# A change to a kernel

A Trainium2 kernel in raw Bass. Each change is traced through the code before it is run; then its result is given, and at the end why.

## The inputs

From the reference program:

~~~python
D_MODEL = 1024
BATCH = 1
SEQ = 512
DEPTH = 2
S5_WIDTH = D_MODEL // 2
S5_GROUP_CH = 16
S5_GROUPS = S5_WIDTH // S5_GROUP_CH
S5_STATE = 64
LRU_WIDTH = D_MODEL // 2
LRU_BLOCKS = 8
LRU_BLOCK_DIM = LRU_WIDTH // LRU_BLOCKS
CONV_WIDTH = 4
RG_C = 8.0
EVEN_IN = S5_WIDTH + 2 * LRU_WIDTH
EVEN_OUT = S5_WIDTH + LRU_WIDTH
MLA_HEADS = 8
Q_LORA = 384
KV_LORA = 256
NOPE_DIM = 128
ROPE_DIM = 64
V_DIM = 128
QK_DIM = NOPE_DIM + ROPE_DIM
MLA_IN = Q_LORA + KV_LORA + ROPE_DIM
ROPE_THETA = 10000.0
Q_BLOCK = 128
N_GROUPS = 8
EXPERTS_PER_GROUP = 8
N_EXPERTS = N_GROUPS * EXPERTS_PER_GROUP
TOP_K = 2
D_EXPERT = 256
MOE_BLOCK = 128
N_EVEN = (DEPTH + 1) // 2
N_ODD = DEPTH // 2
RMS_EPS = 1e-6
NEG_INF = -1e30
kernel_name = "hybrid_s5_rglru_mla_hmoe"
~~~

The reference program's inputs, by name, type and shape:

~~~text
x: float32 [1, 512, 1024]
positions: int32 [1, 512]
ev_norm: float32 [1, 1024]
ev_w_in: float32 [1, 1024, 1536]
s5_lambda_re: float32 [1, 32, 64]
s5_lambda_im: float32 [1, 32, 64]
s5_log_dt: float32 [1, 32]
s5_b_re: float32 [1, 32, 64, 16]
s5_b_im: float32 [1, 32, 64, 16]
s5_c_re: float32 [1, 32, 16, 64]
s5_c_im: float32 [1, 32, 16, 64]
s5_d: float32 [1, 32, 16]
s5_glu_w: float32 [1, 512, 512]
s5_glu_b: float32 [1, 512]
lru_conv_w: float32 [1, 4, 512]
lru_conv_b: float32 [1, 512]
lru_wa: float32 [1, 8, 64, 64]
lru_ba: float32 [1, 512]
lru_wi: float32 [1, 8, 64, 64]
lru_bi: float32 [1, 512]
lru_lambda: float32 [1, 512]
ev_w_out: float32 [1, 1024, 1024]
od_norm: float32 [1, 1024]
mla_w_in: float32 [1, 1024, 704]
mla_cq_norm: float32 [1, 384]
mla_ckv_norm: float32 [1, 256]
mla_w_uq: float32 [1, 384, 1536]
mla_w_ukv: float32 [1, 256, 2048]
mla_q_norm: float32 [1, 192]
mla_k_norm: float32 [1, 192]
mla_w_o: float32 [1, 1024, 1024]
ffn_norm: float32 [2, 1024]
moe_w_group: float32 [2, 1024, 8]
moe_b_group: float32 [2, 8]
moe_w_expert: float32 [2, 1024, 64]
moe_b_expert: float32 [2, 64]
moe_w1: float32 [2, 64, 1024, 256]
moe_w3: float32 [2, 64, 1024, 256]
moe_w2: float32 [2, 64, 256, 1024]
~~~

## The kernel

This version passes the check below. Parts that the changes do not touch are left out, as marked.

~~~python
import math
import concourse.bass as bass
from concourse import mybir
from contextlib import ExitStack
import numpy as np
F32 = mybir.dt.float32
I32 = mybir.dt.int32
ALU = mybir.AluOpType
ACT = mybir.ActivationFunctionType
AX = mybir.AxisListType
P = 128
D = 1024
T = 512
TC = T // P
KC = D // P
# ... lines 16 to 20 left out
H = 8
QL, KVL, NOPE, ROPE, VD = 384, 256, 128, 64, 128
QK = NOPE + ROPE
MLA_IN = QL + KVL + ROPE
ATT_SCALE = 1.0 / math.sqrt(QK)
NG, EG = 8, 8
NE = NG * EG
# ... lines 28 to 30 left out
ROWS = 4 * CAP
# ... lines 32 to 34 left out
NOROW = 8 * T
# ... lines 36 to 51 left out
ORDER = [0, 1, 6] + [b for i in range(4) for b in (2 + i, 7 + 3 * i, 8 + 3 * i, 9 + 3 * i)]
NP = len(ORDER)
NBLK = NP
TIMES = [(p, r) for p, b in enumerate(ORDER) for _, _, r in strips(b)]
WHEN = {r: t for t, (p, r) in enumerate(TIMES)}
PASS_AT = [p for p, r in TIMES]
C_ID, C_UP, C_ONE, C_ID2, C_MASK = 0, 128, 256, 384, 448
C_T, C_I, C_DESC, C_INVF = 576, 1088, 1120, 1128
C_LATE, C_ROW, C_WIDE, C_ID8, C_PIX = 1160, 1224, 1288, 1352, 1360
C_END = 1361
# ... lines 62 to 81 left out
        np.float32(10000.0), np.arange(0, ROPE, 2, dtype=np.float32) / np.float32(ROPE), dtype=np.float32)
    return c
def hybrid_decoder(nc, a, out):
    ctx = ExitStack()
    with ctx:
        def sb(name, shape, dt=F32):
            return ctx.enter_context(nc.sbuf_tensor(name, shape, dt))
        def sem(name):
            return ctx.enter_context(nc.semaphore(name))
        ring = [sb(f"ring{b}", [P, 3, KC * DE]) for b in range(RING)]
        x = sb("x", [P, TC, D])
        rega = sb("region_a", [P, TC * D])
        regb = sb("region_b", [P, KC * T])
        wbuf = sb("wbuf", [P, 2 * KC * 512])
        gain = sb("gain", [P, D])
        con = sb("con", [P, C_END])
        extra = sb("extra", [P, 4096])
        smalls = sb("smalls", [P, 922])
        scr = sb("scr", [P, 2944])
        blkidx = sb("blkidx", [P, NBLK], I32)
        elist = sb("elist", [1, NE], I32)
        ovi = sb("ovi", [1, OVMAX + 2], I32)
        ps = ctx.enter_context(nc.psum_tensor("ps", [P, 8, 512], F32))
# ... lines 105 to 121 left out
        hrow = [nc.dram_tensor(f"hrow{l}", [T, D], F32, kind="Internal").ap() for l in range(2)]
# ... lines 123 to 127 left out
        s_ssq, s_root = sem("s_ssq"), sem("s_root")
# ... lines 129 to 132 left out
        s_v = sem("s_v")
# ... lines 134 to 139 left out
        def vlink(ins):
            chain["v"] += 1
            ins.then_inc(s_v, 1)
            nc.vector.wait_ge(s_v, chain["v"])
        def glink(ins):
            chain["g"] += 1
            ins.then_inc(s_g, 1)
            nc.gpsimd.wait_ge(s_g, chain["g"])
# ... lines 148 to 151 left out
        V, S, G, TE = nc.vector, nc.scalar, nc.gpsimd, nc.tensor
# ... lines 153 to 159 left out
        def norm_sums(n):
            for c in range(TC):
# ... lines 162 to 164 left out
                S.activation(root[:, c:c + 1], ssq[:, c:c + 1], ACT.Sqrt, bias=eps, scale=1.0 / D)\
                    .then_inc(s_root, 1)
        def norm_scalar(n):
            for c in range(TC):
                S.wait_ge(s_tr, TC * n + c + 1)
                S.activation(hT[:, 0:4, c * P:(c + 1) * P],
                             ps[:, nbank(n, c), :].rearrange("p (k t) -> p k t", k=4), ACT.Copy).then_inc(s_eva, 1)
        def norm_rows(n, c):
            V.wait_ge(s_root, TC * n + c + 1)
# ... lines 174 to 421 left out
        def even_scalar():
            S.wait_ge(s_prm, 1)
            S.activation(s5q[1], s5q[2], ACT.Exp).then_inc(s_pra, 1)
            S.activation(mag4, s5q[2], ACT.Exp, scale=float(LC)).then_inc(s_pra, 1)
# ... lines 426 to 443 left out
            for n in range(2 * MT):
                S.wait_ge(s_s5p, UTE + n + 1)
                S.activation(wb[n // MT][:, (n % MT) * T:(n % MT + 1) * T], ps[:, ((4, 0)[n // MT] + n % MT), :],
                             ACT.Copy).then_inc(s_s5e, 1)
# ... lines 448 to 487 left out
        def lru_out(m):
# ... lines 489 to 491 left out
            S.activation(xT[:, m, 3:3 + T], ps[:, 4 + m, :], ACT.Copy).then_inc(s_pje, 1)
        def tt(o, p, q, op):
            vlink(V.tensor_tensor(o, p, q, op))
        def ts(o, p, s1, op1, s2=None, op2=None):
            if s2 is None:
                vlink(V.tensor_scalar(o, p, s1, None, op1))
            else:
                vlink(V.tensor_scalar(o, p, s1, s2, op1, op2))
# ... lines 500 to 541 left out
        def even_vector():
# ... lines 543 to 595 left out
            for dst, (p1, p2, op) in ((bd[0], (pwr, pwi, ALU.subtract)), (bd[1], (pwi, pwr, ALU.add))):
                for i in range(LC):
                    V.tensor_tensor(bt4[0][:, :, i, :], qr, up(p1, LC - 1 - i), ALU.mult)
                    ins = V.tensor_tensor(bt4[1][:, :, i, :], qi_, up(p2, LC - 1 - i), ALU.mult)
# ... lines 600 to 610 left out
            for b, (p1, p2, sign) in enumerate(((pwr, pwi, 1.0), (pwi, pwr, -1.0))):
                V.tensor_tensor(c1, each_power(cre), each_row(p1), ALU.mult)
                tt(c2, each_power(cim), each_row(p2), ALU.mult)
                for g in range(2):
                    r = slice(64 * g, 64 * g + 64)
                    ins = V.scalar_tensor_tensor(wc[b][r, :, :, 16 * g:16 * g + 16], c1[r, :, :, :], sign, c2[r, :, :, :],
# ... lines 617 to 619 left out
            def conv(m):
# ... lines 621 to 624 left out
                for j in range(3):
                    ins = V.scalar_tensor_tensor(xfT[m], xT[:, m, j:j + T], convw[j][:, m:m + 1], xfT[m],
# ... lines 627 to 683 left out
        def even_gpsimd():
# ... lines 685 to 687 left out
            G.nop().then_inc(s_xpad, 1)
            for b in range(2):
                glink(G.memset(wc[b].rearrange("p s j n -> p (s j n)"), 0.0))
            G.nop().then_inc(s_xpad, 1)
            G.dma_start(lruw, a["p_gate_w"]).then_inc(s_lw, 16)
            G.wait_ge(s_brd, 1)
            G.tensor_copy(b0[0], bd[0][:, :, LC - 1, :])
            glink(G.tensor_copy(b0[1], bd[1][:, :, LC - 1, :]))
            G.nop().then_inc(s_wc, 1)
            G.wait_ge(s_prm, 2)
            glink(G.memset(toep, 0.0))
            G.nop().then_inc(s_wc, 1)
            G.wait_ge(s_pj, MT)
            glink(G.tensor_copy(by_group(dec), mag4[:, :, None].to_broadcast([P, NS5, NC])))
            glink(G.memset(by_group(dec)[:, :, 0:1], 0.0))
            G.nop().then_inc(s_wc, 1)
            G.wait_ge(s_con, 16)
            G.wait_ge(s_par, 16 * NPAR)
            glink(G.tensor_tensor(eye32, id2[:, 0:32], id2[:, 32:64], ALU.add))
            dg = ct5[1].rearrange("p s j h -> p (s j h)")[:, 0:512].rearrange("p (s n) -> p s n", s=NS5)
            glink(G.tensor_tensor(dg, eye32[:, None, :].to_broadcast([P, NS5, 32]),
                                  dskip[:, :, None].to_broadcast([P, NS5, 32]), ALU.mult))
            G.wait_ge(s_te, 4 * LC)
            for i in range(LC):
                r = slice(32 * i, 32 * i + 32)
                ins = G.tensor_tensor(toep[r, :, 32 * i:32 * i + 32], toep[r, :, 32 * i:32 * i + 32], dg[r, :, :], ALU.add)
            glink(ins)
            G.nop().then_inc(s_wc, 1)
            for m in range(MT):
                G.wait_ge(s_lr, m + 1)
                G.wait_ge(s_pje, MT + m + 1)
                G.tensor_tensor(gT[:, m, :], iT[:, m, :], gT[:, m, :], ALU.mult).then_inc(s_yb, 1)
        HW = MLA_IN // 2
        win = [v.rearrange("p (k n) -> p k n", k=KC) for v in (r2[:, 0:KC * HW], wbuf[:, 4608:4608 + KC * HW])]
        wuq = wbuf[:, 0:3 * H * QK].rearrange("p (k n) -> p k n", k=3)
        wukv = regb[:, :].rearrange("p (k n) -> p k n", k=2)
        vbuf = rega[:, :].rearrange("p (c n) -> p c n", c=TC)
# ... lines 725 to 730 left out
        rows = [r1[:, 2560:6144], r3[:, 0:3584]]
        qif = [r[:, 0:H * QK] for r in rows]
        kif = [r[:, 1536:1536 + H * NOPE] for r in rows]
        qi = [r.rearrange("p (h d) -> p h d", h=H) for r in qif]
        ki = [r.rearrange("p (h d) -> p h d", h=H) for r in kif]
        rp = [r[:, 2560:3584].rearrange("p (h d) -> p h d", h=2 * H) for r in rows]
        sq = extra[:, 0:1536]
        cbuf = extra[:, 1536:1536 + MLA_IN]
        pr = [r3[:, 4096 + i * 512:4608 + i * 512] for i in range(4)] + [sq[:, i * 512:(i + 1) * 512] for i in range(2)]
        pT = [extra[:, 2240 + i * 512:2752 + i * 512] for i in range(3)] + [sq[:, 1024:1536]]
        SBANK = (0, 1, 2, 7)
        kro = extra[:, 3776:4032].rearrange("p (c d) -> p c d", c=TC)
        half = ROPE // 2
        rt = [cbuf[:, i * 256:(i + 1) * 256].rearrange("p (h d) -> p h d", h=H) for i in range(2)]
        scl, nscl = extra[:, 4032:4064], extra[:, 4064:4096]
# ... lines 746 to 753 left out
        css, croot, crs = small(2), small(2), small(2)
        hss, hroot, hrs, krss = small(16), small(16), small(16), small(1)
        mx, nb, rs, ri = small(3), small(3), small(3), small(3)
        s_pos = sem("s_pos")
        s_ang, s_rsn = sem("s_ang"), sem("s_rsn")
        s_win, s_ukv = sem("s_win"), sem("s_ukv")
        s_c = sem("s_c")
        s_cr = sem("s_cr")
        s_cn = sem("s_cn")
        s_ct = sem("s_ct")
        s_cte = sem("s_cte")
# ... lines 765 to 787 left out
        def copied(u):
            return s_qa, u + 1
        def odd_tensor():
            for c in range(TC):
                if c == 0:
                    TE.wait_ge(s_win, 48)
                for n in range(2):
                    for k in range(KC):
                        last = TE.matmul(ps[:, 4 * n + c, 0:HW], hT[:, k, c * P:(c + 1) * P], win[n][:, k, :],
                                         start=k == 0, stop=k == KC - 1)
                last.then_inc(s_c, 1)
                if c:
                    odd_ctrans(c - 1)
            for u, (kind, c, n) in enumerate(UNITS):
                if u == 0:
                    TE.wait_ge(s_cte, 2)
                if u == 3:
                    odd_ctrans(TC - 1)
                    TE.wait_ge(s_ukv, 16)
                if u in (4, 6):
                    TE.wait_ge(s_cte, u // 2 + 1)
# ... lines 809 to 812 left out
                if kind == "q":
                    for k in range(3):
                        last = TE.matmul(bank, cT[:, k, cc], wuq[:, k, n * 512:(n + 1) * 512],
# ... lines 816 to 878 left out
        def odd_scalar():
# ... lines 880 to 903 left out
            for u, (kind, c, n) in enumerate(UNITS):
                bank = ps[:, UBANK[u % 8], :]
                S.wait_ge(s_q, u + 1)
                if kind == "q":
                    if c >= 2 and n == 0:
                        S.wait_ge(s_q, unit("t", c - 2, 5) + 1)
                    S.activation(qif[c % 2][:, n * 512:(n + 1) * 512], bank, ACT.Copy).then_inc(s_qa, 1)
# ... lines 911 to 933 left out
                if n < 2:
                    S.activation(qTn[:, 4 * n:4 * n + 4, cc], src, ACT.Copy, scale=gnq).then_inc(s_qa, 1)
                elif n in (3, 4):
                    S.activation(kTn[:, 4 * (n - 3):4 * (n - 3) + 4, cc], src, ACT.Copy, scale=gnk).then_inc(s_qa, 1)
                else:
                    S.activation((qTr, kTr)[n // 3][:, :, cc], src, ACT.Copy).then_inc(s_qa, 1)
                if n == 1 and c + 1 < TC:
                    keys_root(c + 1)
            for n in range(H * TC + 4):
# ... lines 943 to 950 left out
                if m >= 0:
# ... lines 952 to 955 left out
                    S.activation(pT[m % 4][:, 0:nk], ps[:, 3 + m % 2, 0:nk], ACT.Copy).then_inc(s_pte, 1)
        def odd_vector():
# ... lines 958 to 993 left out
            for c in range(TC):
# ... lines 995 to 1006 left out
                def turn(t):
                    return t[:, c:c + 1, :].to_broadcast([P, H, half])
                t1, t2 = q_[:, :, NOPE:NOPE + half], q_[:, :, NOPE + half:QK]
                f1, f2 = p_[:, 0:8, 0:half], p_[:, 0:8, half:ROPE]
                V.tensor_tensor(rt[0], t2, turn(qss), ALU.mult)
                V.tensor_tensor(rt[1], t1, turn(qcs), ALU.mult)
                V.tensor_tensor(f1, t1, turn(qcc), ALU.mult)
                tt(f2, t2, turn(qsc), ALU.mult)
# ... lines 1015 to 1017 left out
                vlink(V.reduce_sum(hss[:, 8:16], sq[:, 0:H * NOPE].rearrange("p (h d) -> p h d", h=H), AX.X))
# ... lines 1019 to 1023 left out
                vlink(V.reciprocal(hrs, hroot))
# ... lines 1025 to 1030 left out
            for n in range(H * TC + 7):
                if n < H * TC:
# ... lines 1033 to 1037 left out
                    vlink(V.reduce_max(mx[:, b:b + 1], bank[:, 0:nk], AX.X))
# ... lines 1039 to 1042 left out
                if 0 <= m < H * TC:
                    b = m % 3
                    V.wait_ge(s_ex, m + 1)
                    vlink(V.reciprocal(ri[:, b:b + 1], rs[:, b:b + 1]))
# ... lines 1047 to 1059 left out
        R, R2 = scr[:, 0:1024], scr[:, 1024:2048]
        t8e = R2[:, 192:224].rearrange("p (c g) -> p c g", c=TC)
        s8 = R2[:, 224:256].rearrange("p (c g) -> p c g", c=TC)
        j8 = R2[:, 256:320].rearrange("p (j c e) -> p j c e", j=2, c=TC)
        u8 = R2[:, 320:352].rearrange("p (c e) -> p c e", c=TC)
        oh = R2[:, 352:384].rearrange("p (c g) -> p c g", c=TC)
        t8 = R2[:, 384:416].rearrange("p (c g) -> p c g", c=TC)
        eg = R2[:, 416:448].rearrange("p (c g) -> p c g", c=TC)
        o1 = R2[:, 448:480].rearrange("p (c g) -> p c g", c=TC)
        o2 = R2[:, 480:512].rearrange("p (c g) -> p c g", c=TC)
        o12 = R2[:, 448:512].rearrange("p (j c e) -> p j c e", j=2, c=TC)
        e1, e2, e3 = R2[:, 0:64], R2[:, 64:128], R2[:, 128:192]
        mm = R2[:, 512:768].rearrange("p (c e) -> p c e", c=TC)
        wk = R2[:, 768:1024].rearrange("p (c e) -> p c e", c=TC)
        eqt = R2[0:NE, 768:768 + NE]
        ovb, ovs = scr[:, 2048:2112], scr[:, 2112:2176]
        turn_of, wide = scr[:, 2176:2240], scr[:, 2240:2304]
        cnts = scr[:, 2304:2368]
        tokf, gatef = scr[:, 2368:2368 + NBLK], scr[:, 2400:2400 + NBLK]
        hid = scr[:, 2432:2432 + DE]
        hidT = scr[:, 2688:2688 + FC * ROWS].rearrange("p (f s) -> p f s", f=FC)
        ovw = R2[0:1, :].rearrange("p (i e) -> p i e", i=16)
        gmx, v1, v2, pg, g12, tm, vd = small(4), small(4), small(4), small(4), small(8), small(4), small(4)
# ... lines 1083 to 1087 left out
        xtr = regb[:, 0:KC * ROWS].rearrange("p (k s) -> p k s", k=KC)
        xin = [regb[:, 1024:2048], R]
        back = regb[:, 2048:2560].rearrange("p (c t) -> p c t", c=TC)
        yo = regb[:, 3072:4096]
# ... lines 1092 to 1098 stand in the diff
        xxtr = R[:, 512:1024].rearrange("p (k s) -> p k s", k=KC)
        xback = R2[0:XR, 0:512].rearrange("p (c t) -> p c t", c=TC)
        xtmp = R2[:, 512:768].rearrange("p (c s) -> p c s", c=TC)
        xtmp2 = R2[:, 768:1024].rearrange("p (c s) -> p c s", c=TC)
        xhid = R2[0:XR, 512:768]
# ... lines 1104 to 1115 stand in the diff
        s_lg = sem("s_lg")
        s_gu = sem("s_gu")
# ... lines 1118 to 1120 left out
        s_hst = sem("s_hst")
        s_oh0, s_fr, s_fre = sem("s_oh0"), sem("s_fr"), sem("s_fre")
        s_hot, s_tab, s_dst = sem("s_hot"), sem("s_tab"), sem("s_dst")
        s_ec, s_er, s_el = sem("s_ec"), sem("s_er"), sem("s_el")
        s_xi = [sem(f"s_xi{j}") for j in range(2)]
        s_xtp, s_xte = sem("s_xtp"), sem("s_xte")
        s_up, s_si, s_ac = sem("s_up"), sem("s_si"), sem("s_ac")
        s_ht, s_hte = sem("s_ht"), sem("s_hte")
        s_sel = sem("s_sel")
        s_dn, s_ye = sem("s_dn"), sem("s_ye")
        s_cb, s_ca = sem("s_cb"), sem("s_ca")
# ... lines 1132 to 1138 stand in the diff
            for _ in range(n):
                TE.matmul(ps[:, 7, :], ident, tcount, start=True, stop=True)
        def route_tensor(l):
# ... lines 1142 to 1161 left out
            keep_clock(5)
            TE.wait_ge(s_rt, l + 1)
            rk = ps[:, 4, 0:TC * NE]
            TE.matmul(rk, tri, mm[:, :, :], start=True, stop=False)
            for b in range(TC - 1):
                last = TE.matmul(rk[:, (b + 1) * NE:TC * NE], ones, mm[:, b:b + 1, :].to_broadcast([P, TC - 1 - b, NE]),
                                 start=False, stop=b == TC - 2)
            last.then_inc(s_rc, 1)
# ... lines 1170 to 1190 stand in the diff
            tt(t8, t8, con[:, C_DESC:C_DESC + 8][:, None, :].to_broadcast([P, TC, 8]), ALU.mult)
            vlink(V.reduce_max(tm, t8, AX.X))
            tt(oneh, t8, tm[:, :, None].to_broadcast([P, TC, 8]), ALU.is_equal)
        def of_choice(out, src):
            ohb = oh[:, :, :, None].to_broadcast([P, TC, NG, EG])
            tt(wk[:, :, :].rearrange("p c (g e) -> p c g e", g=NG), src, ohb, ALU.mult)
            vlink(V.reduce_sum(u8, wk[:, :, :].rearrange("p c (g e) -> p c e g", g=NG), AX.X))
            tt(j8, o12, u8[:, None, :, :].to_broadcast([P, 2, TC, EG]), ALU.mult)
            vlink(V.reduce_sum(out, j8.rearrange("p j c e -> p (j c) e"), AX.X))
        def by_expert(v):
            return v.rearrange("p (g e) -> p g e", g=NG)[:, None, :, :].to_broadcast([P, TC, NG, EG])
        def route_vector(l):
# ... lines 1203 to 1210 left out
            vlink(V.reduce_sum(eg, w4.rearrange("p c g e -> p c e g"), AX.X))
# ... lines 1212 to 1216 left out
               s8[:, :, None, :].to_broadcast([P, TC, NG, EG]), ALU.mult)
            V.nop().then_inc(s_rt, 1)
# ... lines 1219 to 1225 stand in the diff
            for c in range(TC):
                for e in range(2):
                    ins = V.tensor_scalar(oh0[:, c, 64 * e:64 * (e + 1)], tcount[:, 0:64], rk01[:, c, e:e + 1],
                                          mm[:, c, e:e + 1], ALU.is_equal, ALU.mult)
                ins.then_inc(s_oh0, 1)
            of_choice(rk8, rk.rearrange("p c (g e) -> p c g e", g=NG))
# ... lines 1232 to 1241 stand in the diff
            vlink(V.tensor_tensor_scan(e2, ones[:, 0:NE], e1, 0.0, ALU.mult, ALU.add))
            ts(hn, e2[:, NE - 1:NE], -(STATIC - 1.0), ALU.add)
            stt(e3, e2, 2.0, tcount[:, 0:NE], ALU.mult, ALU.subtract)
            stt(e3, e3, hn, e1, ALU.subtract, ALU.mult)
            stt(e1, e2, e2[:, NE - 1:NE], late, ALU.subtract, ALU.mult)
            tt(e3, e3, e1, ALU.subtract)
            tt(turn_of, e3, tcount[:, 0:NE], ALU.add)
            stt(wide, turn_of, STATIC + HEAVY - 0.5, two, ALU.is_lt, ALU.mult)
            ts(e1, turn_of, float(STATIC + HEAVY), ALU.min, 32.0, ALU.mult)
            stt(e1, turn_of, 32.0, e1, ALU.mult, ALU.add)
            ts(e2, turn_of, STATIC + HEAVY - 0.5, ALU.is_gt, 64.0, ALU.mult)
            tt(e1, e1, e2, ALU.add)
            tt(e1, e1, row, ALU.add)
# ... lines 1255 to 1260 stand in the diff
            stt(dest8, wide8, -8192.0, code8, ALU.mult, ALU.add)
            tt(dest8, dest8, rk8, ALU.add)
            tt(dest8, dest8, far8, ALU.add)
            ts(blk8, dest8, 1.0 / ROWS, ALU.mult, -(ROWS - 1) / (2.0 * ROWS), ALU.add)
            ts(blk8, blk8, ROUND, ALU.add)
            ts(blk8, blk8, -ROUND, ALU.add)
# ... lines 1267 to 1273 stand in the diff
            V.wait_ge(s_re, 2 * l + 2)
            vlink(V.reduce_sum(pg, t8e, AX.X))
            vlink(V.reciprocal(pg, pg))
            ts(v2, v1, 1.0, ALU.add)
# ... lines 1278 to 1297 stand in the diff
            if q:
                V.wait_ge(s_cb, 8 * n)
            V.tensor_scalar(back.rearrange("p c t -> p (c t)"), tcount, tokf[:, b:b + 1], gatef[:, b:b + 1],
                            ALU.is_equal, ALU.mult).then_inc(s_sel, 1)
        def extra_places(l):
# ... lines 1303 to 1307 left out
            vlink(V.tensor_tensor_scan(ovs, ones[:, 0:NE], ovb, 0.0, ALU.mult, ALU.add))
            tt(ovb, ovs, ovb, ALU.subtract)
            of_choice(ov8, by_expert(ovb))
            stt(ov8, ov8, float(CAP), over8, ALU.mult, ALU.add)
            stt(ovd, ov8, -float(CAP), far8, ALU.add, ALU.add)
            ts(ovd, ovd, -FAR, ALU.add)
        def extra_counts(l):
            for i in range(2):
                tt(ovw[:, :, :], ovs[0:1, None, :].to_broadcast([1, 16, NE]),
                   con[0:1, C_I + 16 * i:C_I + 16 * (i + 1)][:, :, None].to_broadcast([1, 16, NE]), ALU.is_le)
                vlink(V.reduce_sum(ovf[0:1, 16 * i:16 * (i + 1)], ovw[:, :, :], AX.X))
            ts(ovf[0:1, 0:32], ovf[0:1, 0:32], float(NE - 1), ALU.min)
            ts(ovf[0:1, 32:33], ovs[0:1, NE - 1:NE], 0.5, ALU.mult, 0.25, ALU.add)
            ts(ovf[0:1, 32:33], ovf[0:1, 32:33], ROUND, ALU.add)
            ts(ovf[0:1, 32:33], ovf[0:1, 32:33], -ROUND, ALU.add)
            vlink(V.tensor_copy(ovi[0:1, :], ovf[0:1, :]))
            V.nop().then_inc(s_ov, 1)
        def route_scalar(l):
# ... lines 1326 to 1333 stand in the diff
            return xin[j].rearrange("p (q k) -> p k q", k=KC)[:, k, :]
        def up_weights(b, k):
            return w13[b].rearrange("p a (k f) -> p k a f", k=KC)[:, k, :, :]
# ... lines 1337 to 1339 left out
        def gather(n):
            l, q = n // NP, n % NP
            if q > 1:
                G.wait_ge(s_xtp, 2 * (n - 1))
            b = ORDER[q]
# ... lines 1345 to 1350 stand in the diff
                gather(NP * l + q)
        def te_rows(n):
            l, q = n // NP, n % NP
            if q:
# ... lines 1355 to 1375 stand in the diff
            TE.wait_ge(s_ac, n + 1)
            if n:
# ... lines 1378 to 1381 left out
        def te_down(n):
            l, q = n // NP, n % NP
            TE.wait_ge(s_hte, n + 1)
            for r, t in strip_slots(q):
                TE.wait_ge(s_w2[t % SLOTS], 16 * turn(l, t))
            if n:
                TE.wait_ge(s_ca, 8 * n)
            for nh in range(2):
                for f in range(FC):
                    at = f * D + nh * 512
                    for r, t in strip_slots(q):
                        last = TE.matmul(ps[r, 6 + nh, :], hidT[:, f, r], w2[t % SLOTS][:, at:at + 512],
                                         start=f == 0, stop=f == FC - 1)
                last.then_inc(s_dn, 1)
        def te_combine(n):
            TE.wait_ge(s_ye, 2 * n + 2)
            TE.wait_ge(s_sel, n + 1)
            for i in range(8):
                if 8 * n + i > 3:
                    TE.wait_ge(s_ca, 8 * n + i - 3)
                TE.matmul(ps[:, SUMS[i % 4], :], back[:, i // 2, :], yo[:, (i % 2) * 512:(i % 2 + 1) * 512],
# ... lines 1403 to 1424 stand in the diff
                S.activation(xtr[:, 4:8, :].rearrange("p k s -> p (k s)"), ps[:, 1, :], ACT.Copy).then_inc(s_xte, 1)
            def gate(n):
                S.wait_ge(s_up, n + 1)
# ... lines 1428 to 1430 left out
            def yout(n):
# ... lines 1432 to 1434 left out
                S.activation(yo[:, 512:1024], ps[:, 7, :], ACT.Copy).then_inc(s_ye, 1)
            rows(NP * l)
# ... lines 1437 to 1445 stand in the diff
            V.wait_ge(s_cb, 8 * n + i + 1)
            xs = x[:, i // 2, (i % 2) * 512:(i % 2 + 1) * 512]
            V.tensor_tensor(xs, ps[:, SUMS[i % 4], :], xs, ALU.add).then_inc(s_ca, 1)
        def moe_vector(l):
            def rows(n):
                V.wait_ge(s_xtp, 2 * n + 1)
                if n:
                    V.wait_ge(s_up, n)
                V.tensor_copy(xtr[:, 0:4, :].rearrange("p k s -> p (k s)"), ps[:, 0, :]).then_inc(s_xte, 1)
# ... lines 1455 to 1467 left out
            def all_added(n):
                if n:
                    V.wait_ge(s_ca, 8 * n)
                for c in range(TC):
                    added(n, 2 * c)
# ... lines 1473 to 1492 stand in the diff
                    extra_counts(l)
                if q >= NP - 2:
                    all_added(n)
                if q == NP - 2:
# ... lines 1497 to 1501 left out
        def up_weights_load(b, w, e, s):
            for n, name in enumerate(("moe_w1", "moe_w3")):
                src = a[name][w][bass.ds(e, 1), :, :].rearrange("a (p k) f -> p (a k f)", k=KC)
                nc.sync.dma_start(w13[b][:, n, :], src).then_inc(s, 16)
        def down_weights_load(b, w, e, s):
# ... lines 1507 to 1513 stand in the diff
            SP = nc.sync
            SP.wait_ge(s_el, l + 1)
            for q in range(NP):
                todo = []
                for t in range(STATIC, NE):
                    if PASS_AT[t] == q:
                        r = TIMES[t][1]
# ... lines 1521 to 1528 stand in the diff
        OG, OT, OX, OUP, OSI, OAC, OHT, OHE, ODN, OYE = range(1, 11)
        STEPS = 18
        OVPAIR = (OVMAX + 1) // 2
        def overflow(eng, l):
            eng.wait_ge(s_ov, l + 1)
            return eng.value_load(ovi[0:1, 32:33], min_val=0, max_val=OVPAIR)
        def extra_blocks(eng, l, nov, body):
            n = NP * l + NP - 2
            with eng.If(0 < nov):
# ... lines 1538 to 1543 stand in the diff
        def extra_tensor(l, nov):
            st = s_ostep[l]
            def body(i):
# ... lines 1547 to 1557 left out
                TE.wait_ge(s_ow[l], 96 * (i + 1))
                TE.sem_inc(s_gate4, 1)
# ... lines 1560 to 1566 stand in the diff
                TE.sem_inc(s_gate4, 1)
                for f in range(FC):
# ... lines 1569 to 1572 left out
                for nh in range(2):
                    for f in range(FC):
                        for g in range(2):
                            r = slice(CAP * g, CAP * (g + 1))
                            at = f * D + nh * 512
                            last = TE.matmul(ps[r, 6 + nh, :], xhidT[:, f, r], w2[4 + g][:, at:at + 512],
                                             start=f == 0, stop=f == FC - 1)
                last.then_inc(st, 1)
                for c in range(TC):
                    TE.wait_ge(st, STEPS * i + OYE + 2 * c)
                    TE.sem_inc(s_gate4, 1)
                    for nh in range(2):
                        last = TE.matmul(ps[:, 6 + nh, :], xback[:, c, :], xyo[:, nh * 512:(nh + 1) * 512],
# ... lines 1586 to 1596 left out
        def extra_vector(l, nov):
            st = s_ostep[l]
            def body(i):
# ... lines 1600 to 1604 left out
                xlink(l, V.tensor_tensor(xhotg, xhot, each(g12, 0), ALU.mult), i, 2)
                xlink(l, V.tensor_tensor(xtmp2, xtmp, each(g12, 1), ALU.mult), i, 3)
                xlink(l, V.tensor_tensor(xhotg, xhotg, xtmp2, ALU.add), i, 4)
                xlink(l, V.tensor_tensor(xhot, xhot, xtmp, ALU.add), i, 5)
                xlink(l, V.tensor_scalar(ovd, ovd, -float(XR), None, ALU.add), i, 6)
                V.nop().then_inc(st, 1)
                V.wait_ge(st, STEPS * i + OT)
                for b in range(2):
                    V.tensor_copy(xxtr[:, 4 * b:4 * b + 4, :],
# ... lines 1614 to 1630 left out
        def extra_sync(l):
            SP = nc.sync
# ... lines 1633 to 1643 stand in the diff
        NPAR = 2
        block = ctx.enter_context(nc.Block())
        @block.sync
        def _(sp):
            for c in range(TC):
                sp.dma_start(x[:, c, :], a["x"][c * P:(c + 1) * P, :]).then_inc(s_x[c], 16)
                if c == 0:
                    sp.dma_start(con[:, 0:P], a["p_const"][:, 0:P]).then_inc(s_id, 16)
            wv = a["ev_w_in"].rearrange("(p k) n -> p k n", k=KC)
            sp.dma_start(wcol[0], wv[:, :, 0:512]).then_inc(s_ev_x[0], 16)
            sp.dma_start(con[:, P:C_END], a["p_const"][:, P:C_END]).then_inc(s_con, 16)
            sp.dma_start(wcol[1], wv[:, :, 512:1024]).then_inc(s_ev_x[1], 16)
            sp.wait_ge(s_s5p, LC)
            sp.dma_start(wcol[0], wv[:, :, 1024:1536]).then_inc(s_ev_x[2], 16)
            wo = a["ev_w_out"].rearrange("(k p) n -> p k n", p=P)
            sp.wait_ge(s_pj, 2 * MT)
            sp.dma_start(glu, a["p_glu_w"]).then_inc(s_gw, 16)
            sp.wait_ge(s_cy, MT)
            for n in range(2):
                sp.dma_start(wout0[n], wo[:, :, n * 512:(n + 1) * 512]).then_inc(s_wb[n], 16)
            sp.wait_ge(s_yb, MT)
# ... lines 1665 to 1668 left out
            sp.wait_ge(s_op, 8)
# ... lines 1670 to 1672 left out
            down_load(0, 5)
            moe_sync(0)
# ... lines 1675 to 1684 stand in the diff
            wo = a["mla_w_o"].rearrange("(k p) n -> p k n", p=P)
            for n in range(2):
                sp.dma_start(wout[n], wo[:, :, n * 512:(n + 1) * 512]).then_inc(s_wb[n], 16)
            sp.wait_ge(s_sc, H * TC)
# ... lines 1689 to 1693 left out
            sp.wait_ge(s_op, 9)
            up_load(1, 5)
            sp.wait_ge(s_op, 16)
# ... lines 1697 to 1701 left out
            sp.wait_ge(s_out, 16 * TC)
# ... lines 1703 to 1737 left out
        def _(act):
# ... lines 1739 to 1746 left out
            for l in range(2):
                norm_scalar(1 + 2 * l)
                for c in range(TC):
                    act.wait_ge(s_h, TC * (2 * l + 1) + c + 1)
                    act.dma_start(hrow[l][c * P:(c + 1) * P, :], h[:, c, :]).then_inc(s_hst, 16)
                route_scalar(l)
                moe_scalar(l)
                if l:
                    for c in range(TC):
                        act.wait_ge(s_ca, 8 * (2 * NP - 1) + 2 * c + 2)
# ... lines 1757 to 1839 left out
~~~

## The check

Each version is built for the chip and then run in the instruction-level simulator with its race detector on. The run must end, and the outputs must be finite and agree with the reference within bounds. A version can fail by a data race, a semaphore race, a deadlock, NaN or inf, wrong values, a read of memory that it has not written, or a refusal by the build. The simulator fills memory that was never written with NaN and refuses most reads of bytes that still belong to an earlier tile.

## Change 1, to the kernel above

~~~diff
--- before.py
+++ after.py
@@ -1092,7 +1092,7 @@
         hot_s = regb[:, 2048:3072].rearrange("p (j s) -> p j s", j=8)
         oh0 = regb[:, 3072:3584].rearrange("p (c s) -> p c s", c=TC)
         hot_b = regb[:, 3584:3584 + 8 * NBLK].rearrange("p (j b) -> p j b", j=8)
-        hot_v = [regb[:, 3744 + 160 * i:3744 + 160 * i + 8 * NBLK].rearrange("p (j b) -> p j b", j=8) for i in range(2)]
+        hot_v = regb[:, 3744:3744 + 16 * NBLK].rearrange("p (j i b) -> p j i b", j=8, i=2)
         XR = 2 * CAP
         xhot = R[:, 0:TC * XR].rearrange("p (c s) -> p c s", c=TC)
         xhotg = R[:, 256:256 + TC * XR].rearrange("p (c s) -> p c s", c=TC)
@@ -1104,12 +1104,19 @@
         xhidT = R2[:, 768:768 + FC * XR].rearrange("p (f s) -> p f s", f=FC)
         xyo = regb[0:XR, 3072:4096]
         w13 = [ring[b][:, 0:2, :] for b in range(RING)]
-        w13 += [v.rearrange("p (a n) -> p a n", a=2) for v in (wbuf[:, 0:4096], extra[:, :])]
+        w13 += [v.rearrange("p (a n) -> p a n", a=2) for v in (wbuf[:, 0:4096], extra[:, :], rega[:, :])]
         w2 = [ring[b][:, 2, :] for b in range(RING)] + [wbuf[:, 4096:6144], wbuf[:, 6144:8192]]
         SLOTS = len(w2)
         TURNS = [len(range(b, NE, SLOTS)) for b in range(SLOTS)]
+        UP_LAST = 56
+        UP_SLOT = [t % 7 if t < UP_LAST else (t - UP_LAST) % 6 for t in range(NE)]
+        UP_TURNS = [UP_SLOT.count(b) for b in range(7)]
         def turn(l, t):
             return TURNS[t % SLOTS] * l + t // SLOTS + 1
+        def up_turn(l, t):
+            return UP_TURNS[UP_SLOT[t]] * l + UP_SLOT[:t + 1].count(UP_SLOT[t])
+        def up_before(t):
+            return max(u for u in range(t) if UP_SLOT[u] == UP_SLOT[t])
         def strip_slots(q):
             return [(slice(at, at + n), WHEN[r]) for at, n, r in strips(ORDER[q])]
         s_rw = sem("s_rw")
@@ -1132,7 +1139,8 @@
         s_ov = sem("s_ov")
         s_ow = [sem(f"s_ow{l}") for l in range(2)]
         s_ostep = [sem(f"s_ostep{l}") for l in range(2)]
-        s_w13 = [sem(f"s_w13{b}") for b in range(SLOTS)]
+        s_w13 = [sem(f"s_w13{b}") for b in range(SLOTS + 1)]
+        s_hb = [sem(f"s_hb{l}") for l in range(2)]
         s_w2 = [sem(f"s_w2{b}") for b in range(SLOTS)]
         s_gate, s_gate4 = sem("s_gate"), sem("s_gate4")
         def keep_clock(n):
@@ -1170,21 +1178,19 @@
             for b in range(TC):
                 last = TE.matmul(ps[:, 5, 0:NE], ones, mm[:, b, :], start=b == 0, stop=b == TC - 1)
             last.then_inc(s_rc, 1)
-            keep_clock(1)
-            for c in range(TC):
-                TE.wait_ge(s_oh0, TC * l + c + 1)
-                for nh in range(2):
+            for nh in range(2):
+                for c in range(TC):
+                    TE.wait_ge(s_oh0, TC * l + c + 1)
                     last = TE.matmul(ps[:, 2 + nh, :], oh0[:, c, :], h[:, c, nh * 512:(nh + 1) * 512],
                                      start=c == 0, stop=c == TC - 1)
-            last.then_inc(s_fr, 1)
-        def places_tensor(l):
-            for i in range(2):
-                TE.wait_ge(s_hot, 2 * l + i + 1)
-                for j in range(8):
-                    last = TE.matmul(ps[:, 6 - i, 0:NBLK], hot_s[:, j, :], hot_v[i][:, j, :], start=j == 0, stop=j == 7)
-                last.then_inc(s_tab, 1)
+                last.then_inc(s_fr, 1)
             TE.wait_ge(s_ec, l + 1)
             TE.matmul(ps[0:1, 7, 0:NE], ecol[0:NE, :], ident[0:NE, 0:NE], start=True, stop=True).then_inc(s_er, 1)
+        def places_tensor(l):
+            TE.wait_ge(s_hot, l + 1)
+            for j in range(8):
+                last = TE.matmul(ps[:, 3, 0:2 * NBLK], hot_s[:, j, :], hot_v[:, j, :, :], start=j == 0, stop=j == 7)
+            last.then_inc(s_tab, 1)
         def first_max(oneh, val, best):
             vlink(V.reduce_max(best, val, AX.X))
             tt(t8, val, best[:, :, None].to_broadcast([P, TC, 8]), ALU.is_equal)
@@ -1219,7 +1225,6 @@
             tt(t8, gl, gmx[:, :, None].to_broadcast([P, TC, 8]), ALU.subtract)
             tt(vd, v2, v1, ALU.subtract)
             V.nop().then_inc(s_gu, 1)
-            vlink(V.memset(xin[1], 0.0))
             rk = ps[:, 4, 0:TC * NE].rearrange("p (c e) -> p c e", c=TC)
             V.wait_ge(s_rc, 2 * l + 1)
             vlink(V.tensor_copy(rk01, rk[:, :, 0:2]))
@@ -1232,10 +1237,8 @@
             V.wait_ge(s_rc, 2 * l + 2)
             vlink(V.tensor_copy(cnts, ps[:, 5, 0:NE]))
             turns(l)
+            expert_list(l)
             places(l)
-            gates(l)
-            gated_places(l)
-            expert_list(l)
         def turns(l):
             late, row, two = (con[:, i:i + NE] for i in (C_LATE, C_ROW, C_WIDE))
             stt(e1, cnts, CAP + 0.5, late, ALU.is_gt, ALU.mult)
@@ -1255,6 +1258,9 @@
             stt(e1, wide, 8192.0, e1, ALU.mult, ALU.add)
         def places(l):
             of_choice(code8, by_expert(e1))
+            V.wait_ge(s_er, l + 1)
+            V.tensor_copy(elist[:, :], ps[0:1, 7, 0:NE]).then_inc(s_el, 1)
+            gates(l)
             ts(wide8, code8, 8191.5, ALU.is_gt)
             stt(over8, wide8, -float(CAP), rk8, ALU.mult, ALU.add)
             ts(far8, over8, CAP - 0.5, ALU.is_gt, FAR, ALU.mult)
@@ -1267,7 +1273,8 @@
             stt(dest8, blk8, -float(ROWS), dest8, ALU.mult, ALU.add)
             tt(hot_b, tcount[:, None, 0:NBLK].to_broadcast([P, 8, NBLK]),
                blk8[:, :, None].to_broadcast([P, 8, NBLK]), ALU.is_equal)
-            tt(hot_v[0], hot_b, con[:, C_ID8:C_ID8 + 8][:, :, None].to_broadcast([P, 8, NBLK]), ALU.mult)
+            tt(hot_v[:, :, 0, :], hot_b, con[:, C_ID8:C_ID8 + 8][:, :, None].to_broadcast([P, 8, NBLK]), ALU.mult)
+            tt(hot_v[:, :, 1, :], hot_b, g12[:, :, None].to_broadcast([P, 8, NBLK]), ALU.mult)
             V.tensor_tensor(hot_s, tcount[:, None, 0:ROWS].to_broadcast([P, 8, ROWS]),
                             dest8[:, :, None].to_broadcast([P, 8, ROWS]), ALU.is_equal).then_inc(s_hot, 1)
         def gates(l):
@@ -1278,20 +1285,16 @@
             vlink(V.reciprocal(v2, v2))
             tt(g12[:, 0:4], pg, v2, ALU.mult)
             tt(g12[:, 4:8], g12[:, 0:4], v1, ALU.mult)
-        def gated_places(l):
-            V.tensor_tensor(hot_v[1], hot_b, g12[:, :, None].to_broadcast([P, 8, NBLK]), ALU.mult).then_inc(s_hot, 1)
         def expert_list(l):
             ts(eqt, turn_of[0:NE, :], con[0:NE, C_PIX:C_PIX + 1], ALU.is_equal)
             tt(eqt, eqt, tcount[0:NE, 0:NE], ALU.mult)
             V.reduce_sum(ecol[0:NE, :], eqt, AX.X).then_inc(s_ec, 1)
+        def index_vector(l):
+            V.wait_ge(s_tab, l + 1)
+            V.tensor_scalar(blkidx[:, :], ps[:, 3, 0:NBLK], float(NOROW), None, ALU.add).then_inc(s_dst, 1)
         def tables_vector(l):
-            V.wait_ge(s_tab, 2 * l + 1)
-            V.tensor_scalar(blkidx[:, :], ps[:, 6, 0:NBLK], float(NOROW), None, ALU.add).then_inc(s_dst, 1)
-            ts(tokf, ps[:, 6, 0:NBLK], float(NOROW), ALU.add)
-            V.wait_ge(s_tab, 2 * l + 2)
-            vlink(V.tensor_copy(gatef, ps[:, 5, 0:NBLK]))
-            V.wait_ge(s_er, l + 1)
-            V.tensor_copy(elist[:, :], ps[0:1, 7, 0:NE]).then_inc(s_el, 1)
+            ts(tokf, ps[:, 3, 0:NBLK], float(NOROW), ALU.add)
+            vlink(V.tensor_copy(gatef, ps[:, 3, NBLK:2 * NBLK]))
         def pick(n):
             q = n % NP
             b = ORDER[q]
@@ -1326,8 +1329,9 @@
             S.wait_ge(s_gu, l + 1)
             S.activation(t8e, t8, ACT.Exp).then_inc(s_re, 1)
             S.activation(v1, vd, ACT.Exp).then_inc(s_re, 1)
-            S.wait_ge(s_fr, l + 1)
-            S.activation(xin[0], ps[:, 2:4, :].rearrange("p b n -> p (b n)"), ACT.Copy).then_inc(s_fre, 1)
+            for nh in range(2):
+                S.wait_ge(s_fr, 2 * l + nh + 1)
+                S.activation(xin[0][:, nh * 512:(nh + 1) * 512], ps[:, 2 + nh, :], ACT.Copy).then_inc(s_fre, 1)
         def h_block(c, k):
             return h[:, c, :].rearrange("p (q k) -> p k q", k=KC)[:, k, :]
         def xin_block(j, k):
@@ -1345,6 +1349,8 @@
             G.indirect_dma_start(xin[q % 2], None, hrow[l], bass.IndirectOffsetOnAxis(ap=blkidx[:, b:b + 1], axis=0),
                                  bounds_check=T - 1, oob_is_err=False).then_inc(s_xi[q % 2], 16)
         def moe_gpsimd(l):
+            G.wait_ge(s_root, TC * (2 * l + 2))
+            glink(G.memset(xin[1], 0.0))
             G.wait_ge(s_hst, 64 * l + 64)
             G.wait_ge(s_dst, l + 1)
             for q in range(1, NP):
@@ -1355,21 +1361,23 @@
                 TE.wait_ge(s_xi[q % 2], 16 * (NP // 2 * l + (q + 1) // 2))
                 TE.wait_ge(s_xte, 2 * n)
             else:
-                TE.wait_ge(s_fre, l + 1)
+                TE.wait_ge(s_fre, 2 * l + 2)
             for k in range(KC):
                 last = TE.transpose(ps[:, k // 4, (k % 4) * ROWS:(k % 4 + 1) * ROWS], xin_block(q % 2, k), ident)
                 if k % 4 == 3:
                     last.then_inc(s_xtp, 1)
         def te_up(n):
             l, q = n // NP, n % NP
-            TE.wait_ge(s_xte, 2 * n + 2)
+            TE.wait_ge(s_xte, 2 * n + (2 if q else 1))
             for r, t in strip_slots(q):
-                TE.wait_ge(s_w13[t % SLOTS], 32 * turn(l, t))
+                TE.wait_ge(s_w13[UP_SLOT[t]], 32 * up_turn(l, t))
             if q:
                 TE.wait_ge(s_ac, n)
             for k in range(KC):
+                if k == 4:
+                    TE.wait_ge(s_xte, 2 * n + 2)
                 for r, t in strip_slots(q):
-                    last = TE.matmul(ps[r, 2, :], xtr[:, k, r], up_weights(t % SLOTS, k),
+                    last = TE.matmul(ps[r, 2, :], xtr[:, k, r], up_weights(UP_SLOT[t], k),
                                      start=k == 0, stop=k == KC - 1)
             last.then_inc(s_up, 1)
         def te_hidden(n):
@@ -1403,22 +1411,30 @@
                           start=True, stop=True).then_inc(s_cb, 1)
         def moe_tensor(l):
             te_rows(NP * l)
-            places_tensor(l)
             for q in range(NP):
                 n = NP * l + q
                 te_up(n)
+                if q == 0:
+                    places_tensor(l)
                 if 0 < q < NP - 1:
                     te_combine(n - 1)
-                if q < NP - 1:
+                if 0 < q < NP - 1:
                     te_rows(n + 1)
                 te_hidden(n)
                 te_down(n)
+                if q == 0:
+                    te_rows(n + 1)
                 if q >= NP - 2:
                     te_combine(n)
                 if q == NP - 2:
                     extra_tensor(l, overflow(TE, l))
         def moe_scalar(l):
             def rows(n):
+                if n % NP == 0:
+                    S.wait_ge(s_xtp, 2 * n + 1)
+                    if n:
+                        S.wait_ge(s_up, n)
+                    S.activation(xtr[:, 0:4, :].rearrange("p k s -> p (k s)"), ps[:, 0, :], ACT.Copy).then_inc(s_xte, 1)
                 S.wait_ge(s_xtp, 2 * n + 2)
                 if n:
                     S.wait_ge(s_up, n)
@@ -1437,9 +1453,11 @@
             for q in range(NP):
                 n = NP * l + q
                 gate(n)
-                if q < NP - 1:
+                if 0 < q < NP - 1:
                     rows(n + 1)
                 yout(n)
+                if q == 0:
+                    rows(n + 1)
                 if q == NP - 2:
                     extra_scalar(l, overflow(S, l))
         def added(n, i):
@@ -1473,20 +1491,21 @@
                     added(n, 2 * c + 1)
                     if n == NP - 1 and c:
                         norm_rows(2, c - 1)
-            rows(NP * l)
-            tables_vector(l)
-            pick(NP * l)
             for q in range(NP):
                 n = NP * l + q
                 gated(n)
+                if q == 0:
+                    index_vector(l)
                 if 0 < q < NP - 1:
                     all_added(n - 1)
-                if q < NP - 1:
                     rows(n + 1)
                 hidden(n)
+                if q == 0:
+                    tables_vector(l)
                 yout(n)
-                if 0 < q:
-                    pick(n)
+                if q == 0:
+                    rows(n + 1)
+                pick(n)
                 if q == 0:
                     extra_places(l)
                 if q == 1:
@@ -1507,7 +1526,7 @@
             src = a["moe_w2"][w][bass.ds(e, 1), :, :].rearrange("a (p k) f -> p (a k f)", k=FC)
             nc.sync.dma_start(w2[b], src).then_inc(s, 16)
         def up_load(l, e):
-            up_weights_load(e % SLOTS, l, e, s_w13[e % SLOTS])
+            up_weights_load(UP_SLOT[e], l, e, s_w13[UP_SLOT[e]])
         def down_load(l, e):
             down_weights_load(e % SLOTS, l, e, s_w2[e % SLOTS])
         def moe_sync(l):
@@ -1521,8 +1540,12 @@
                         e = SP.value_load(elist[0:1, r:r + 1], min_val=0, max_val=NE - 1)
                         todo.append((t, e))
                 for t, e in todo:
-                    SP.wait_ge(s_up, NP * l + PASS_AT[t - SLOTS] + 1)
-                    up_weights_load(t % SLOTS, l, e, s_w13[t % SLOTS])
+                    if t == 6:
+                        SP.wait_ge(s_fr, 2 * l + 2)
+                        SP.wait_ge(s_hst, 64 * l + 64)
+                    else:
+                        SP.wait_ge(s_up, NP * l + PASS_AT[up_before(t)] + 1)
+                    up_weights_load(UP_SLOT[t], l, e, s_w13[UP_SLOT[t]])
                 for t, e in todo:
                     SP.wait_ge(s_dn, 2 * (NP * l + PASS_AT[t - SLOTS]) + 2)
                     down_weights_load(t % SLOTS, l, e, s_w2[t % SLOTS])
@@ -1538,6 +1561,7 @@
                 if eng is TE:
                     eng.wait_ge(s_xte, 2 * n + 4)
                     eng.wait_ge(s_ca, 8 * n + 8)
+                    eng.wait_ge(s_hb[l], 16)
                 with eng.Fori(0, OVPAIR) as i:
                     with eng.If(i < nov):
                         body(i)
@@ -1560,7 +1584,7 @@
                 for k in range(KC):
                     for g in range(2):
                         r = slice(CAP * g, CAP * (g + 1))
-                        last = TE.matmul(ps[r, 2, :], xxtr[:, k, r], up_weights(4 + g, k),
+                        last = TE.matmul(ps[r, 2, :], xxtr[:, k, r], up_weights(2 + g, k),
                                          start=k == 0, stop=k == KC - 1)
                 last.then_inc(st, 1)
                 TE.wait_ge(st, STEPS * i + OAC)
@@ -1633,11 +1657,12 @@
             nov = overflow(SP, l)
             with SP.If(0 < nov):
                 SP.wait_ge(s_dn, 2 * (NP * l + NP - 2) + 2)
+                SP.dma_start(h, hrow[l].rearrange("(c p) d -> p c d", p=P)).then_inc(s_hb[l], 16)
                 with SP.Fori(0, OVPAIR) as i:
                     with SP.If(i < nov):
                         for g in range(2):
                             e = SP.value_load(ovi[0:1, bass.ds(2 * i + g, 1)], min_val=0, max_val=NE - 1)
-                            up_weights_load(4 + g, l, e, s_ow[l])
+                            up_weights_load(2 + g, l, e, s_ow[l])
                             down_weights_load(4 + g, l, e, s_ow[l])
                         SP.wait_ge(s_ostep[l], STEPS * (i + 1))
                         SP.sem_inc(s_gate, 1)
@@ -1675,10 +1700,10 @@
             extra_sync(0)
             wv = a["mla_w_in"].rearrange("(p k) n -> p k n", k=KC)
             sp.wait_ge(s_dn, 2 * (NP - 1))
-            sp.dma_start(wuq, a["mla_w_uq"].rearrange("(k p) n -> p k n", p=P)).then_inc(s_win, 16)
+            sp.dma_start(win[0], wv[:, :, 0:HW]).then_inc(s_win, 16)
             sp.dma_start(win[1], wv[:, :, HW:2 * HW]).then_inc(s_win, 16)
             sp.wait_ge(s_up, NP)
-            sp.dma_start(win[0], wv[:, :, 0:HW]).then_inc(s_win, 16)
+            sp.dma_start(wuq, a["mla_w_uq"].rearrange("(k p) n -> p k n", p=P)).then_inc(s_win, 16)
             sp.wait_ge(s_c, TC)
             sp.dma_start(wukv, a["mla_w_ukv"].rearrange("(k p) n -> p k n", p=P)).then_inc(s_ukv, 16)
             sp.wait_ge(s_q, unit("kv", TC - 1, 3) + 1)
~~~

### Trace

1. Diff, in order.
- `hot_v` becomes one view, regb 3744 onward, `[P,8,2,NBLK]`.
- `w13` gains slot 6 = `rega`. `UP_SLOT`, `UP_TURNS`, `up_turn` and `up_before` are new, as are a seventh `s_w13` and `s_hb`.
- `route_tensor`: `keep_clock(1)` goes, the first-row matmuls run per half and increment `s_fr` twice, and the expert row to bank 7 moves here. `places_tensor` is one product into bank 3.
- `route_vector`: the `xin[1]` memset leaves Vector. `expert_list` moves ahead of `places`; the `elist` copy and `gates` move into `places`.
- `route_scalar`: two copies to `xin[0]`, two `s_fre`.
- `moe_gpsimd`: `s_root` wait, then memset of `xin[1]`.
- `te_rows`, `te_up` and the `moe_*` loops: pass 0 reordered.
- SP: slot 6 waits, extra blocks in up slots 2 and 3, `h` reloaded, `win[0]` and `wuq` exchanged.

2. View sizes. NP = 3 + 16 = 19. `hot_b` ends at 3584 + 152 = 3736. `hot_v` ends at 3744 + 304 = 4048, below 4096. The matmul moves 38 columns into bank 3 columns 0:38. In bounds.

3. Slot arithmetic. `ROWS = 4 * CAP` and `turn_of` has 64 entries. Six wide blocks of 2 strips and 13 of 4 give 12 + 52 = 64; the `strips` body is left out, but the total fits. Pass 0 then has t 0,1; pass 2 has 4..7; pass 16 has 52..55; pass 17 has 56..59; pass 18 has 60..63. Up slots: t=6 gives 6, t=7 gives 0, t=55 gives 6, t=56..59 give 0..3, t=60..63 give 4,5,0,1. `UP_TURNS` is [10,10,9,9,9,9,8]. The layer 1 wait for t=0 is 32*(10+1), equal to ten loads plus one. Counts agree.

4. Can SP deadlock on the up loads? t=62 waits for the up of t=56, pass 17. Pass 17's up and down loads were issued one trip earlier, so TE reaches it. t=60 waits on t=53, pass 16. In the down loop t=62 waits on pass 17's down, which TE does before the extra blocks. No cycle there.

5. Extra blocks use up slots 2,3 and down slots 4,5. Pass 18 uses up 4,5,0,1 and down 60%6..63%6 = 0..3. These are disjoint, and `SP.wait_ge(s_dn, 2 * (NP * l + NP - 2) + 2)` puts the loads after pass 17.

6. `win[0]` goes to `r2[:, 0:2816]`, by its name ring 2, whose last normal up reader is t=58 in pass 17. `s_dn >= 2*(NP-1)` covers it. `wuq` covers wbuf 0:4608, including up slot 4, which t=60 reads in pass 18; it now follows `sp.wait_ge(s_up, NP)`. TE still waits for 48. The exchange holds.

7. Slot 6 against `h`. t=6 waits `s_fr` 2l+2 and `s_hst` 64l+64: both matmul halves and all four stores of `h` are done. The reload of `h` follows pass 17, after t=55, and TE waits `s_hb` before the extra body. The stores to `hrow` were awaited by the same SP queue. Closed by those waits.

8. Expert list. `eqt` is R2 768:832, inside `wk` 768:1024. `V.reduce_sum(ecol...)` is unlinked, and `of_choice` next writes `wk`. This is a write after a read on one engine. The Trainium skill's VectorE page says the next op starts when the pipe empties, and warns only of read-after-write. The older operation has consumed its input, so this gives no concrete failure. `s_er` comes after the first-row matmuls, whose `s_oh0` increments Vector issued earlier, so Vector's wait there ends.

9. Bank 3. TE writes it in `places_tensor` after `te_rows(0)` waited `s_fre` 2l+2, so Scalar has read the old half. `tables_vector` reads it after `hidden(0)`. The bank of `te_hidden` and the value of `SUMS` are in left-out lines. `te_combine(0)` needs `s_sel`, incremented by `pick(0)` after the reads. Only `te_hidden` stays undecided.

10. Pass 0 order. TE does up 0, places, hidden, down, rows 1. Vector does gated, index, hidden, tables, yout, rows 1, pick, then `extra_places`. Scalar does gate, yout, rows 1. Each wait has an earlier producer: `s_dst` after `s_tab`, then the gather and `s_xi[1]`, then rows 1. `yo` overlaps `hot_v`, but yout follows `s_dn`, after places. `back` overlaps `hot_s`, but `pick` follows `s_tab`.

11. The moved memset. `xin[1]` is regb 1024:2048. The old write stood on Vector after the logits had been processed (`gl` minus `gmx`, then `s_gu`), hence after TE's router products. In `moe_gpsimd` the new one has only `G.wait_ge(s_root, TC * (2 * l + 2))` ahead of it. Which accesses of these bytes follow the fourth root? The roots come from `norm_sums`. After root c, Vector's `norm_rows` makes the row, TE transposes it, and Scalar in `norm_scalar(1 + 2l)` writes `hT[:, 0:4, c*P:(c+1)*P]` after `s_tr`.

12. Where is `hT`? Its definition is left out. It needs KC*T = 4096 columns, exactly regb's declaration `[P, KC * T]`; rega has the shape of `h`. In the odd layer `wukv = regb` is loaded only after `sp.wait_ge(s_c, TC)`, the signal of the last matmul reading `hT`, while `win` occupies r2 and wbuf and `cbuf` occupies extra. The printed lines point to `hT` being regb. Its k = 2,3 are then columns 1024:2048, exactly `xin[1]`.

13. Trip at l=0: `s_root` reaches 8 when the fourth root of norm 1 is finished. For c=3 the row scaling, transposes, Scalar copy into `hT` and router products are all still to come. In `moe_gpsimd` no further wait stands ahead of the memset; its `s_hst` and `s_dst` waits stand after it. Nothing printed orders it against Scalar's writes of k=2,3 or TE's reads of them. At l=1 `s_root` 16 gives the same picture. The later gather is ordered after the memset by `glink`, which does not help `hT`.

14. Weighing. Slots, turns, the weight exchange and the `h` reload close. The bank of `te_hidden` is unseen. The moved memset lost its order after the router products, and its new wait precedes the last writes of the buffer it appears to share. With that aliasing the detector should meet an unordered write pair in layer 0, before any wrong value reaches an output. The forecast is a data race on regb 1024:2048; the remaining doubt is the unseen definition of `hT`.

Verdict before the run: it fails with a data race (chance of passing: 30 in 100).

### Result

The version failed with a data race.

~~~text
RaceCondition: Single-core race (core 0)
WRITE(scr) without proper synchronization with prior op READ(scr) which is DVE instruction #255, but this WRITE is only synchronized with DVE instructions through #254.
Prior Instruction I-4309 : DVE TensorReduce wait:S[s_v]>=166 out=[dt.float32@smalls_set+888:[[922, 64], [1, 1]]] in=[dt.float32@scr_set+1792:[[2944, 64], [1, 64]]] op=AluOpType.add axis=AxisListType.X  update:S[s_ec]++1
Current Instruction I-4310 : DVE TensorTensor out=[dt.float32@scr_set+1792:[[2944, 128], [1, 256]]] in=[dt.float32@scr_set+1024:[[2944, 128], [0, 4], [1, 64]], dt.float32@scr_set+1376:[[2944, 128], [1, 32], [0, 8]]] op=AluOpType.mult  update:S[s_v]++1
~~~

## Trying a fix

Step 8 names this pair but takes engine order as enough; the detector does not. I-4309, DVE #255, is the `ecol` reduction: it reads `eqt` at scr 1024 + 768 = 1792, 64 columns, and increments only `s_ec`. I-4310 is the product in `of_choice`, called first by `places`; it writes `wk`, 256 columns from the same 1792. The last `vlink` before it, on the product into `eqt`, synchronizes Vector only through #254. Moving `expert_list(l)` ahead of `places(l)` set this off; before, no `wk` write followed directly. Vector has to wait for the completion of the reduction before it reuses `wk`. A wait on `s_ec` inside `expert_list` supplies that and keeps the new order and the signal to TE. The other signals that the change moved on Vector have no such direct overwrite in the printed lines.

~~~diff
--- before.py
+++ after.py
@@ -1290,4 +1290,5 @@
             tt(eqt, eqt, tcount[0:NE, 0:NE], ALU.mult)
             V.reduce_sum(ecol[0:NE, :], eqt, AX.X).then_inc(s_ec, 1)
+            V.wait_ge(s_ec, l + 1)
         def index_vector(l):
             V.wait_ge(s_tab, l + 1)
~~~

`s_ec` rises once per layer, so `l + 1` counts exactly this reduction, and its producer stands ahead of the wait on Vector: no deadlock follows. No space or count changes. The moved memset writes `xin[1]`, which is `R`, scr 0:1024, and not the regb columns of `xin[0]`, so that doubt weakens. What remains is a second fault hidden behind this one, above all bank 3 against the left-out bank of `te_hidden`. A pass is more likely than not. Chance of passing: 70 in 100.

The patched version passed the check.

The run confirms that the wait on `s_ec` closes the pair, and the check finds no second fault; the patched version was not run on a chip. The patch cures the fault and adds no more order than this overwrite needs. The change stays whole. The pass also ends the forecast's doubt about bank 3, in the simulator. No other printed place needs mending.

## Why change 1 failed

The deciding rule comes from the message: on Vector a later write still needs a wait or an explicit drain that covers the earlier read. A signal on the reading instruction gives Vector no order unless Vector itself waits on it, or on something raised after it.

The lines of the pair also stand in the passing kernel. There `expert_list` was called last, and `tables_vector` waited on `s_er`, which Tensor raises only after its own wait on `s_ec`.

For a chip the case is unclear. The Trainium skill's VectorE page has the next op wait for an empty pipe, yet says that one not held starts earlier, and the stale data that it reports there come from reads after writes.

The trace in hindsight. The forecast was right that a data race would come, but by a wrong cause. Step 8 had the real pair and dropped it with "this gives no concrete failure". Its account that the next op "starts when the pipe empties" omits the page's exception for an op that is not held.

Step 11's "`xin[1]` is regb 1024:2048" misreads `xin = [regb[:, 1024:2048], R]`: those columns are `xin[0]`, and `xin[1]` is `R`, scr 0:1024. Step 12's "The printed lines point to `hT` being regb" rests on a left-out definition, and even if it holds, the memset does not touch those bytes. The race that steps 13 and 14 derive from it falls with this: the patched version keeps the same memset and the same `s_root` wait and passes, so "a data race on regb 1024:2048" is refuted in the simulator. Step 6 took `r2` for ring 2 by its name, which is a guess.

To carry over. When a call is moved in front of code that reuses scratch, compare the byte ranges and find the wait or explicit drain on the same Vector queue that covers the last unlinked read; the detector asks for one even for a write after a read on that engine.
